# A change to a kernel

A Trainium2 kernel in Tile. Each change is traced through the code before it is run; then its result is given, and at the end why.

## The inputs

From the reference program:

~~~python
D_MODEL = 1024
BATCH = 1
SEQ = 1024
DEPTH = 1
DEC_BATCH = 1
DEC_SEQ = 512
PAST_LEN = 128
GRID_W = 64
N_MEM = 256
EPS = 1e-6
POOL_GROUPS = 4
POOL_GROUP_DIM = D_MODEL // 8
POOL_WIDTH = POOL_GROUPS * POOL_GROUP_DIM
POOL_WINDOWS = (2, 4, 8, 16)
N_HEADS = 8
N_KV_HEADS = 2
HEAD_DIM = 64
ATTN_WIDTH = N_HEADS * HEAD_DIM
KV_WIDTH = N_KV_HEADS * HEAD_DIM
AXIS_DIM = HEAD_DIM // 2
ROPE_THETA = 10000.0
Q_BLOCK = 128
N_X_HEADS = 4
X_HEAD_DIM = D_MODEL // 8
X_WIDTH = N_X_HEADS * X_HEAD_DIM
N_BRANCH = 3
BRANCH_WIDTH = 512
IN_WIDTHS = (POOL_WIDTH, POOL_WIDTH, ATTN_WIDTH, KV_WIDTH, KV_WIDTH, ATTN_WIDTH, X_WIDTH, X_WIDTH, N_BRANCH * D_MODEL)
IN_DIM = 2 * POOL_WIDTH + 2 * ATTN_WIDTH + 2 * KV_WIDTH + 2 * X_WIDTH + N_BRANCH * D_MODEL
kernel_name = "hybrid_pool_gqa_xattn_gated_encoder"
_drawn_inputs = setup_inputs
def setup_inputs(seed: int = 0) -> dict:
    key = jax.random.key(seed)
    ks = jax.random.split(key, 20)
    f32 = jnp.float32
    nrm = lambda k, shape, s: (jax.random.normal(k, shape, f32) * s).astype(f32)
    return {
        "x_prompt": nrm(ks[0], (BATCH, SEQ, D_MODEL), 1.0),
        "x_sample": nrm(ks[1], (DEC_BATCH, DEC_SEQ, D_MODEL), 1.0),
        "mem_prompt": nrm(ks[2], (BATCH, N_MEM, D_MODEL), 1.0),
        "mem_sample": nrm(ks[3], (DEC_BATCH, N_MEM, D_MODEL), 1.0),
        "ln_pre": 1.0 + nrm(ks[4], (D_MODEL,), 0.02),
        "ln_post": 1.0 + nrm(ks[5], (D_MODEL,), 0.02),
        "ln_mem": 1.0 + nrm(ks[6], (D_MODEL,), 0.02),
        "w_in": nrm(ks[7], (D_MODEL, IN_DIM), D_MODEL ** -0.5),
        "b_merge": nrm(ks[8], (N_BRANCH, D_MODEL), 0.01),
        "q_norm": 1.0 + nrm(ks[9], (HEAD_DIM,), 0.02),
        "k_norm": 1.0 + nrm(ks[10], (HEAD_DIM,), 0.02),
        "w_pool": nrm(ks[11], (POOL_GROUPS, POOL_GROUP_DIM, POOL_GROUP_DIM), POOL_GROUP_DIM ** -0.5),
        "pool_scale": 1.0 + nrm(ks[12], (POOL_WIDTH,), 0.1),
        "w_mem_kv": nrm(ks[13], (D_MODEL, 2 * X_WIDTH), D_MODEL ** -0.5),
        "w_branch": nrm(ks[14], (N_BRANCH, BRANCH_WIDTH, D_MODEL), BRANCH_WIDTH ** -0.5),
        "w_out": nrm(ks[15], (D_MODEL, D_MODEL), D_MODEL ** -0.5),
    }
def setup_inputs(seed=0):
    import zlib
    import numpy as np
    out = dict(_drawn_inputs(seed))
    spreads = {}
    factors = {'ln_pre': 2.683,
     'ln_post': 10.634,
     'ln_mem': 8.0,
     'b_merge': 23.477,
     'q_norm': 8.0,
     'k_norm': 8.0}
    for name, (base, spread) in spreads.items():
        noise = np.random.default_rng([zlib.crc32(name.encode()), seed]).standard_normal(out[name].shape)
        drawn = base * np.exp(spread * noise) if base else spread * noise
        out[name] = __import__('jax').numpy.asarray(drawn.astype(out[name].dtype))
    for name, factor in factors.items():
        out[name] = (out[name] * factor).astype(out[name].dtype)
    return out
~~~

## The kernel

This version passes the check below.

~~~python
from contextlib import ExitStack
import numpy as np
import concourse.bass as bass
import concourse.tile as tile
from concourse import mybir
from concourse._compat import with_exitstack
from concourse.masks import make_identity
F32 = mybir.dt.float32
F32R = mybir.dt.float32r
AF = mybir.ActivationFunctionType
ALU = mybir.AluOpType
AX = mybir.AxisListType
P = 128
D = 1024
KC = D // P
BLK = 512
TT = BLK // P
NH, NG, HD = 8, 2, 64
NXH, XHD, NMEM = 4, 128, 256
WINDOWS = (2, 4, 8, 16)
EPS = 1e-6
PAD = 8
OFF = dict(pool_in=0, pool_gate=512, q=1024, k=1536, v=1664, attn_gate=1792, xq=2304, x_gate=2816, merge=3328)
TILES = {}
def _name(key):
    TILES[key] = len(TILES)
for _f in ("pool_in", "pool_gate", "attn_gate", "xq", "x_gate"):
    for _c in range(4):
        _name((_f, _c))
for _n in range(3):
    for _c in range(8):
        _name(("merge", _n, _c))
for _c in range(4):
    _name(("q", _c))
for _c in range(2):
    _name(("kv", _c))
for _n in range(3):
    for _c in range(4):
        _name(("branch", _n, _c))
for _h in range(4):
    for _c in range(2):
        _name(("out", _h, _c))
for _c in range(4):
    _name(("mk", _c))
for _c in range(4):
    _name(("mv", _c))
_name(("pool", 0))
@with_exitstack
def encoder_kernel(ctx: ExitStack, tc, wt, xs, ms, cols, rows, rope, edge, ys):
    nc = tc.nc
    v, act, pool, pe = nc.vector, nc.scalar, nc.gpsimd, nc.tensor
    const = ctx.enter_context(tc.tile_pool(name="const", bufs=1))
    sb = ctx.enter_context(tc.tile_pool(name="sb", bufs=1))
    st = ctx.enter_context(tc.tile_pool(name="st", bufs=8))
    ps = ctx.enter_context(tc.tile_pool(name="ps", bufs=1, space=bass.MemoryType.PSUM))
    count = [0]
    cost = [0.0]
    def nm(s):
        count[0] += 1
        return f"{s}_{count[0]}"
    def U(dt=F32):
        return sb.tile([P, D], dt, tag="u", bufs=NU, name=nm("u"))
    def HT():
        return sb.tile([P, BLK], F32R, tag="h", bufs=2 * KC, name=nm("h"))
    def PT(dt=F32R):
        return sb.tile([P, 2048], dt, tag="pt", bufs=NPT, name=nm("pt"))
    def HU(dt=F32):
        return sb.tile([P, BLK + 2 * PAD], dt, tag="hu", bufs=NHU, name=nm("hu"))
    def RAW():
        return sb.tile([P, D], F32, tag="raw", bufs=NRAW, name=nm("raw"))
    def A(dt=F32):
        return ps.tile([P, 1024], dt, tag="A", bufs=2, name=nm("A"))
    def B(dt=F32):
        return ps.tile([P, 512], dt, tag="B", bufs=4, name=nm("B"))
    def S(n):
        return st.tile([P, n], F32, tag=f"s{n}", name=nm("s"))
    def run(g):
        for _ in g:
            pass
    def weave(main, fill, share):
        owed = 0.0
        for _ in with_cost(main):
            owed += _ * share
            while owed > 0:
                c = cost[0]
                if next(fill, fill) is fill:
                    owed = -1e30
                    break
                owed -= cost[0] - c
        run(fill)
    def with_cost(g):
        c = cost[0]
        for _ in g:
            yield cost[0] - c
            c = cost[0]
        yield cost[0] - c
    def chain(*gs):
        for g in gs:
            yield from g
    def mm(out, l, r, **k):
        cost[0] += out.free_size() / 2.4
        pe.matmul(out, l, r, **k)
    def tr(out, x, i):
        cost[0] += 107 if i is ident else 56
        pe.transpose(out, x, i[:])
    def mm3(out, l, r, first, last):
        mm(out, l[0], r[0], start=first, stop=False)
        mm(out, l[0], r[1], start=False, stop=False)
        mm(out, l[1], r[0], start=False, stop=last)
    colt = const.tile([P, 44], F32, name="colt")
    nc.sync.dma_start(colt[:], cols)
    ident = const.tile([P, P], F32, name="ident")
    make_identity(nc, ident)
    identr = const.tile([P, P], F32R, name="identr")
    v.tensor_copy(identr[:], ident[:])
    mhalf = const.tile([P, 8], F32, name="mhalf")
    v.memset(mhalf[:], -0.5)
    halo = const.tile([P, 4, PAD], F32, name="halo")
    def late_constants():
        ropet = const.tile([P, 2, 8, HD // 2], F32, name="ropet")
        nc.sync.dma_start(ropet[:].rearrange("p s t d -> p (s t d)"), rope)
        gains = const.tile([P, 2, HD], F32, name="gains")
        nc.sync.dma_start(gains[:].rearrange("p i d -> p (i d)"), rows[0:1, D:D + 128].partition_broadcast(P))
        v.tensor_scalar_mul(gains[:, 0], gains[:, 0], HD ** -0.5)
        lnpost = const.tile([P, D], F32, name="lnpost")
        nc.sync.dma_start(lnpost[:], rows[0:1, 0:D].partition_broadcast(P))
        edget = const.tile([P, 64], F32, name="edget")
        nc.sync.dma_start(edget[:], edge)
        return ropet, gains, lnpost, edget
    def lo_of(out, x, hi):
        v.tensor_tensor(out, x, hi.bitcast(F32), op=ALU.subtract)
    def weights(*key):
        raw = RAW()
        nc.sync.dma_start(raw[:], wt[TILES[key]])
        hi = sb.tile([P, D], F32R, tag="whi", bufs=NW, name=nm("whi"))
        lo = sb.tile([P, D], F32R, tag="wlo", bufs=NW, name=nm("wlo"))
        pool.tensor_scalar(hi[:], raw[:], 1.0, 1.0, op0=ALU.mult, op1=ALU.mult)
        lo_of(lo[:], raw[:], hi[:])
        return hi, lo
    def rstd_of(ss, n, scale):
        r = S(n)
        pool.tensor_scalar(r[:], ss, scale, EPS, op0=ALU.mult, op1=ALU.add)
        pool.tensor_tensor(r[:], r[:], mhalf[:, :n], op=ALU.pow)
        return r
    def norm_rows(src, first=False):
        x, xn, ss = U() if first else RAW(), U(), S(1)
        nc.sync.dma_start(x[:], src)
        act.activation(xn[:], x[:], AF.Square, accum_out=ss[:])
        r = rstd_of(ss[:], 1, 1.0 / D)
        v.tensor_scalar_mul(xn[:], x[:], r[:])
        return xn
    def split_T(src, ntok, gcol, outs):
        for k in range(KC):
            tp = B()
            for t in range(ntok // P):
                tr(tp[:, t * P:(t + 1) * P], src[t][:, k * P:(k + 1) * P], ident)
            g = colt[:, gcol + k:gcol + k + 1]
            hi, lo = outs(k)
            act.activation(hi, tp[:, :ntok], AF.Identity, scale=g)
            v.scalar_tensor_tensor(lo, tp[:, :ntok], g, hi.bitcast(F32), op0=ALU.mult, op1=ALU.subtract)
            yield
    def h_phase(src, h, first=False):
        xn = []
        for t in range(TT):
            xn.append(norm_rows(src[t * P:(t + 1) * P, :], first))
            yield
        def outs(k):
            h.append((HT(), HT()))
            return h[k][0][:], h[k][1][:]
        yield from split_T(xn, BLK, 0, outs)
    def chunk(out, w, h, n=slice(None)):
        for k in range(KC):
            s = slice(k * P, (k + 1) * P)
            mm3(out, (w[0][:, s], w[1][:, s]), (h[k][0][:, n], h[k][1][:, n]), k == 0, k == KC - 1)
            if k % 2:
                yield
    def silu(h, field, c, out):
        b = B()
        yield from chunk(b[:], weights(field, c), h)
        act.activation(out, b[:], AF.Sigmoid)
        v.tensor_tensor(out, b[:], out, op=ALU.mult)
    def silus(h, field, outs):
        for c in range(4):
            if c % 2 == 0:
                outs.append(U())
            yield from silu(h, field, c, outs[c // 2][:, (c % 2) * BLK:(c % 2 + 1) * BLK])
    def split_pair(x):
        t = PT()
        tv = t[:].rearrange("p (c s n) -> p c s n", c=2, s=2)
        xv = x.rearrange("p (c n) -> p c n", c=2)
        act.activation(tv[:, :, 0], xv, AF.Copy)
        lo_of(tv[:, :, 1], xv, tv[:, :, 0])
        return [(tv[:, c, 0], tv[:, c, 1]) for c in range(2)]
    def rope_norm(src, nt, nh, i, t0):
        n = nt * nh
        shape, hshape = [P, nt, nh, HD], [P, nt, nh, HD // 2]
        def view(x):
            return x.rearrange("p (t h d) -> p t h d", t=nt, h=nh)
        ss = S(8)
        t = U()
        qn, t2 = view(t[:, 0:n * HD]), view(t[:, 512:512 + n * HD])
        act.activation(t2, src, AF.Square)
        v.reduce_sum(ss[:, :n].rearrange("p (t h) -> p t h", t=nt), t2, axis=AX.X)
        r = rstd_of(ss[:, :n], n, 1.0 / HD)
        v.tensor_tensor(qn, src, r[:].rearrange("p (t h) -> p t h", t=nt).unsqueeze(3).broadcast_to(shape), op=ALU.mult)
        g = gains[:, i].unsqueeze(1).unsqueeze(1).broadcast_to(shape)
        pool.tensor_tensor(qn, qn, g, op=ALU.mult)
        C, Sn = [ropet[:, x, t0:t0 + nt].unsqueeze(2).broadcast_to(hshape) for x in range(2)]
        ev, od = slice(0, 32), slice(32, 64)
        v.tensor_tensor(t2[:, :, :, ev], qn[:, :, :, od], Sn, op=ALU.mult)
        v.tensor_tensor(t2[:, :, :, od], qn[:, :, :, ev], Sn, op=ALU.mult)
        for x in (ev, od):
            pool.tensor_tensor(qn[:, :, :, x], qn[:, :, :, x], C, op=ALU.mult)
        v.tensor_tensor(qn[:, :, :, ev], qn[:, :, :, ev], t2[:, :, :, ev], op=ALU.subtract)
        v.tensor_tensor(qn[:, :, :, od], qn[:, :, :, od], t2[:, :, :, od], op=ALU.add)
        return qn
    def kv_phase(h, b, kt, vt):
        a = A()
        av = a[:].rearrange("p (t n) -> p t n", t=TT)
        for half in range(2):
            w = weights("kv", half)
            for kk in range(4):
                k = half * 4 + kk
                s = slice(kk * 256, kk * 256 + 256)
                for t in range(TT):
                    ts = slice(t * P, (t + 1) * P)
                    mm3(av[:, t], (h[k][0][:, ts], h[k][1][:, ts]), (w[0][:, s], w[1][:, s]),
                        k == 0 and t % 2 == 0, k == KC - 1 and t % 2 == 1)
                yield
        vv = vt[:, b * TT:(b + 1) * TT]
        src = av[:, :, 128:256].rearrange("p t (g d) -> p t g d", g=NG)
        act.activation(vv[:, :, :, 0], src, AF.Copy)
        lo_of(vv[:, :, :, 1], src, vv[:, :, :, 0])
        rot = rope_norm(av[:, :, 0:128].rearrange("p t (g d) -> p t g d", g=NG), TT, NG, 1, b * TT)
        ss = U(F32R), U(F32R)
        dv = [s[:].rearrange("p (t g r d) -> p t g r d", t=TT, g=NG, r=2) for s in ss]
        for i in range(2):
            act.activation(dv[0][:, :, :, i], rot, AF.Copy)
            lo_of(dv[1][:, :, :, i], rot, dv[0][:, :, :, i])
        yield
        for g in range(NG):
            for s in range(2):
                tp = B(F32R)
                for t in range(TT):
                    tr(tp[:, t * P:(t + 1) * P], dv[s][:, t, g].rearrange("p r d -> p (r d)"), identr)
                act.activation(kt[g][s][:, b * BLK:(b + 1) * BLK], tp[:], AF.Copy)
            yield
    def halo_phase(h):
        b = B()
        for c in range(4):
            yield from chunk(b[:, c * PAD:(c + 1) * PAD], weights("pool_in", c), h, slice(0, PAD))
        act.activation(halo[:].rearrange("p c n -> p (c n)"), b[:, :4 * PAD], AF.Copy)
    def pool_phase(h, b, nb, out):
        raw = RAW()
        nc.sync.dma_start(raw[:, :512], wt[TILES[("pool", 0)], :, :512])
        wp = U(F32R)
        w = wp[:].rearrange("p (s n) -> p s n", s=2)
        pool.tensor_scalar(w[:, 0], raw[:, :512], 1.0, 1.0, op0=ALU.mult, op1=ALU.mult)
        lo_of(w[:, 1], raw[:, :512], w[:, 0])
        gates, mixed = [], []
        def project(c):
            gate = gates[c // 2][:, (c % 2) * BLK:(c % 2 + 1) * BLK]
            o = B()
            s = slice(c * P, (c + 1) * P)
            mm3(o[:], (w[:, 0, s], w[:, 1, s]), mixed[c], True, True)
            v.scalar_tensor_tensor(gate, o[:], colt[:, 40 + c:41 + c], gate, op0=ALU.mult, op1=ALU.mult)
            if c % 2:
                out.extend(split_pair(gates[c // 2][:]))
        for c, win in enumerate(WINDOWS):
            ut, t = HU(), HU()
            bt = B()
            yield from chunk(bt[:], weights("pool_in", c), h)
            n = BLK + 2 * PAD
            act.activation(ut[:, PAD:PAD + BLK], bt[:], AF.Copy)
            for edge_, s in ((b == 0, slice(0, PAD)), (b == nb - 1, slice(PAD + BLK, n))):
                if edge_:
                    v.memset(ut[:, s], 0.0)
                else:
                    v.tensor_copy(ut[:, s], halo[:, c])
            if b < nb - 1:
                v.tensor_copy(halo[:, c], ut[:, BLK:BLK + PAD])
            cur, width = ut, 1
            while width < win:
                v.tensor_tensor(t[:, :n - width], cur[:, :n - width], cur[:, width:n], op=ALU.add)
                cur, n, width = t, n - width, width * 2
            lo = PAD - win // 2
            f = edget[:, c * 16:c * 16 + 16]
            left, right = win // 2, win // 2 - 1
            if b == 0:
                v.tensor_tensor(t[:, lo:lo + left], t[:, lo:lo + left], f[:, :left], op=ALU.mult)
            if b == nb - 1 and right:
                e = lo + BLK
                v.tensor_tensor(t[:, e - right:e], t[:, e - right:e], f[:, 8:8 + right], op=ALU.mult)
            mix = t[:, lo:lo + BLK]
            v.scalar_tensor_tensor(mix, mix, 1.0 / win, ut[:, PAD:PAD + BLK], op0=ALU.mult, op1=ALU.subtract)
            if c % 2 == 0:
                gates.append(U())
            yield from silu(h, "pool_gate", c, gates[c // 2][:, (c % 2) * BLK:(c % 2 + 1) * BLK])
            m = U(F32R)
            mh, ml = m[:, 0:BLK], m[:, BLK:2 * BLK]
            act.activation(mh, mix, AF.Copy)
            lo_of(ml, mix, mh)
            mixed.append((mh, ml))
            if c:
                project(c - 1)
            yield
        project(3)
    def mem_phase(src, out):
        xn = [norm_rows(src[t * P:(t + 1) * P, :]) for t in range(2)]
        mt = PT(), PT()
        m = [[t[:, k * 256:(k + 1) * 256] for t in mt] for k in range(KC)]
        yield from split_T(xn, NMEM, 8, lambda k: m[k])
        mk = [sb.tile([P, 1024], F32R, tag="mkv", bufs=4, name=nm("mk")) for _ in range(2)]
        mv = [sb.tile([P, 1024], F32R, tag="mkv", bufs=4, name=nm("mv")) for _ in range(2)]
        for c in range(0, 4, 2):
            bt = B()
            for i in range(2):
                yield from chunk(bt[:, i * 256:(i + 1) * 256], weights("mk", c + i), m)
            o = slice(c * 256, c * 256 + 512)
            act.activation(mk[0][:, o], bt[:], AF.Copy)
            lo_of(mk[1][:, o], bt[:], mk[0][:, o])
        b = B(), B()
        for kk in range(4):
            w = weights("mv", kk)
            for i in range(2):
                k = kk * 2 + i
                for t in range(2):
                    ts = slice(t * P, (t + 1) * P)
                    mm3(b[t][:], (m[k][0][:, ts], m[k][1][:, ts]),
                        (w[0][:, i * 512:(i + 1) * 512], w[1][:, i * 512:(i + 1) * 512]), k == 0, k == KC - 1)
                yield
        for t in range(2):
            o = slice(t * 512, t * 512 + 512)
            act.activation(mv[0][:, o], b[t][:], AF.Copy)
            lo_of(mv[1][:, o], b[t][:], mv[0][:, o])
        out += [mk, mv]
    def q_phase(h, b, qs):
        aq = A(), A()
        for kk in range(4):
            w = weights("q", kk)
            for i in range(2):
                k = kk * 2 + i
                s = slice(i * 512, i * 512 + 512)
                for t in range(TT):
                    ts = slice(t * P, (t + 1) * P)
                    mm3(aq[t // 2][:, (t % 2) * 512:(t % 2 + 1) * 512], (h[k][0][:, ts], h[k][1][:, ts]), (w[0][:, s], w[1][:, s]), k == 0, k == KC - 1)
                yield
        ds = []
        for t in range(TT):
            src = aq[t // 2][:, (t % 2) * 512:(t % 2 + 1) * 512].rearrange("p (o h d) -> p o h d", o=1, h=NH)
            rot = rope_norm(src, 1, NH, 0, b * TT + t)
            d = U(F32R)
            dv = d[:].rearrange("p (o h s d) -> p o h s d", o=1, h=NH, s=2)
            act.activation(dv[:, :, :, 0], rot, AF.Copy)
            lo_of(dv[:, :, :, 1], rot, dv[:, :, :, 0])
            yield
            q = U(F32R)
            for i in range(2):
                tp = B(F32R)
                for hd in range(4):
                    o = (i * 4 + hd) * P
                    tr(tp[:, hd * P:(hd + 1) * P], d[:, o:o + P], identr)
                act.activation(q[:, i * 512:(i + 1) * 512], tp[:], AF.Copy)
            qs.append(q)
            yield
    def attention(qs, kt, vt, L, gates):
        nch = L // P
        units = [(jp, hd, j) for jp in range(TT // 2) for hd in range(NH) for j in range(2)]
        state = {}
        def scores(i):
            jp, hd, j = units[i]
            g = hd // (NH // NG)
            q = qs[jp * 2 + j][:, hd * P:(hd + 1) * P]
            a = A()
            for n in range(L // 512):
                ns = slice(n * 512, n * 512 + 512)
                mm(a[:, ns], q, kt[g][0][:, ns], start=True, stop=False)
                mm(a[:, ns], q, kt[g][1][:, ns], start=False, stop=True)
            mx, sm, rc = S(1), S(1), S(1)
            v.reduce_max(mx[:], a[:, :L], axis=AX.X, negate=True)
            p = U()
            act.activation(p[:, :L], a[:, :L], AF.Exp, bias=mx[:], accum_out=sm[:])
            v.reciprocal(rc[:], sm[:])
            pool.tensor_scalar(p[:, :L], p[:, :L], rc[:], 1.0, op0=ALU.mult, op1=ALU.mult)
            state[i] = p
        def turn(i):
            jp, hd, j = units[i]
            p = state.pop(i)
            if j == 0:
                state["pt", i // 2] = PT(), PT()
            pv = [t[:, :nch * 256].rearrange("p (c j n) -> p c j n", c=nch, j=2) for t in state["pt", i // 2]]
            tp = A()
            for c in range(nch):
                tr(tp[:, c * P:(c + 1) * P], p[:, c * P:(c + 1) * P], ident)
            tv = tp[:, :L].rearrange("p (c n) -> p c n", c=nch)
            act.activation(pv[0][:, :, j], tv, AF.Copy)
            lo_of(pv[1][:, :, j], tv, pv[0][:, :, j])
        def values(i):
            jp, hd, _ = units[i]
            g = hd // (NH // NG)
            pts = state.pop(("pt", i // 2))
            o = B()
            for c in range(nch):
                for s in range(2):
                    mm(o[:, :256], vt[:, c, g].rearrange("p s d -> p (s d)"), pts[s][:, c * 256:(c + 1) * 256],
                       start=(c == 0 and s == 0), stop=(c == nch - 1 and s == 1))
            r = slice((hd % 2) * 64, (hd % 2) * 64 + 64)
            ot = HU()
            act.activation(ot[r, :256], o[64:128, :256], AF.Copy)
            v.tensor_tensor(ot[r, :256], o[0:64, :256], ot[r, :256], op=ALU.add)
            c = hd // 2
            gs = gates[c // 2][r, (c % 2) * BLK + jp * 256:(c % 2) * BLK + jp * 256 + 256]
            pool.tensor_tensor(gs, gs, ot[r, :256], op=ALU.mult)
        n = len(units)
        for i in range(n + 2):
            if i < n:
                scores(i)
                yield
            if 0 <= i - 1 < n:
                turn(i - 1)
                yield
            if i >= 2 and i % 2 == 1:
                values(i - 2)
                yield
    def cross_in(h, xqs, gates):
        yield from silus(h, "x_gate", gates)
        for c in range(NXH):
            bt = B()
            yield from chunk(bt[:], weights("xq", c), h)
            xq = U(F32R)
            qh, ql = xq[:, 0:BLK], xq[:, BLK:2 * BLK]
            act.activation(qh, bt[:], AF.Copy, scale=XHD ** -0.5)
            v.scalar_tensor_tensor(ql, bt[:], XHD ** -0.5, qh.bitcast(F32), op0=ALU.mult, op1=ALU.subtract)
            xqs.append((qh, ql))
    def cross(xqs, gates, mk, mv, out):
        state = {}
        def scores(c):
            qh, ql = xqs[c]
            a = A()
            ms_ = slice(c * NMEM, (c + 1) * NMEM)
            for t in range(TT):
                ts = slice(t * P, (t + 1) * P)
                mm3(a[:, t * 256:(t + 1) * 256], (qh[:, ts], ql[:, ts]), (mk[0][:, ms_], mk[1][:, ms_]), True, True)
            mx, sm, rc = S(4), S(4), S(4)
            v.reduce_max(mx[:], a[:].rearrange("p (t n) -> p t n", t=TT), axis=AX.X, negate=True)
            p = U()
            for t in range(TT):
                ns = slice(t * 256, t * 256 + 256)
                act.activation(p[:, ns], a[:, ns], AF.Exp, bias=mx[:, t:t + 1], accum_out=sm[:, t:t + 1])
            v.reciprocal(rc[:], sm[:])
            for t in range(TT):
                ns = slice(t * 256, t * 256 + 256)
                pool.tensor_scalar(p[:, ns], p[:, ns], rc[:, t:t + 1], 1.0, op0=ALU.mult, op1=ALU.mult)
            state[c] = p
        def turn(c):
            p = state[c]
            tp = A()
            for m in range(2):
                for t in range(TT):
                    tr(tp[:, m * 512 + t * P:m * 512 + (t + 1) * P], p[:, t * 256 + m * P:t * 256 + (m + 1) * P], ident)
            pt = PT()
            act.activation(pt[:, 0:1024], tp[:], AF.Copy)
            lo_of(pt[:, 1024:2048], tp[:], pt[:, 0:1024])
            state[c] = pt
        def values(c):
            pt = state.pop(c)
            o = B()
            for m in range(2):
                s = slice(m * 512 + c * XHD, m * 512 + (c + 1) * XHD)
                mm3(o[:], (mv[0][:, s], mv[1][:, s]), (pt[:, m * 512:(m + 1) * 512], pt[:, 1024 + m * 512:1024 + (m + 1) * 512]), m == 0, m == 1)
            g = gates[c // 2][:, (c % 2) * BLK:(c % 2 + 1) * BLK]
            v.tensor_tensor(g, o[:], g, op=ALU.mult)
            if c % 2:
                out.extend(split_pair(gates[c // 2][:]))
        for i in range(NXH + 2):
            if i < NXH:
                scores(i)
                yield
            if 0 <= i - 1 < NXH:
                turn(i - 1)
                yield
            if i >= 2:
                values(i - 2)
                yield
    def merge(h, n, br, acc, merged):
        for d in range(KC):
            w = weights("branch", n, d // 2) if d % 2 == 0 else w
            lg = B()
            yield from chunk(lg[:], weights("merge", n, d), h)
            sg = HU()[:, :BLK]
            act.activation(sg, lg[:], AF.Sigmoid, bias=colt[:, 16 + n * 8 + d:17 + n * 8 + d])
            pj = B()
            for k in range(4):
                s = slice((d % 2) * 512 + k * P, (d % 2) * 512 + (k + 1) * P)
                mm3(pj[:], (w[0][:, s], w[1][:, s]), br[k], k == 0, k == 3)
            yield
            if d % 2 == 0 and len(acc) < 4:
                acc.append(U())
                fresh = True
            at = acc[d // 2][:, (d % 2) * BLK:(d % 2 + 1) * BLK]
            if n == ORDER[0]:
                v.tensor_tensor(at, pj[:], sg, op=ALU.mult)
            else:
                v.tensor_tensor(sg, pj[:], sg, op=ALU.mult)
                pool.tensor_tensor(at, at, sg, op=ALU.add)
            if n == ORDER[-1] and d % 2:
                x = acc[d // 2][:]
                mh, ml = U(F32R), U(F32R)
                act.activation(mh[:], x, AF.Copy)
                lo_of(ml[:], x, mh[:])
                for i in range(2):
                    bs = slice(i * BLK, (i + 1) * BLK)
                    merged.append((mh[:, bs], ml[:, bs]))
            yield
    def out_phase(merged, src, dst):
        y = [PT(F32) for _ in range(2)]
        yv = [t[:].rearrange("p (t n) -> p t n", t=2) for t in y]
        for qt in range(4):
            ws = [weights("out", qt, c) for c in range(2)]
            a = A()
            for t in range(TT):
                ts = slice(t * P, (t + 1) * P)
                for k in range(KC):
                    s = slice((k % 4) * 256, (k % 4) * 256 + 256)
                    w = ws[k // 4]
                    mm3(a[:, t * 256:(t + 1) * 256], (merged[k][0][:, ts], merged[k][1][:, ts]), (w[0][:, s], w[1][:, s]), k == 0, k == KC - 1)
                yield
                act.activation(yv[t // 2][:, t % 2, qt * 256:(qt + 1) * 256], a[:, t * 256:(t + 1) * 256], AF.Copy)
        for t in range(TT):
            yt = yv[t // 2][:, t % 2]
            x, o, ss = RAW(), U(), S(1)
            nc.sync.dma_start(x[:], src[t * P:(t + 1) * P, :])
            act.activation(o[:], yt, AF.Square, accum_out=ss[:])
            r = rstd_of(ss[:], 1, 1.0 / D)
            v.scalar_tensor_tensor(o[:], yt, r[:], lnpost[:], op0=ALU.mult, op1=ALU.mult)
            v.tensor_tensor(o[:], o[:], x[:], op=ALU.add)
            nc.sync.dma_start(dst[t * P:(t + 1) * P, :], o[:])
    def block(x, b):
        return x[b * BLK:(b + 1) * BLK, :]
    units = [(g, b) for g in range(len(xs)) for b in range(xs[g].shape[0] // BLK)]
    h = []
    run(h_phase(block(xs[0], xs[0].shape[0] // BLK - 1), h, True))
    ropet, gains, lnpost, edget = late_constants()
    for ui, (g, b) in enumerate(units):
        x, y = xs[g], ys[g]
        L = x.shape[0]
        nb = L // BLK
        if b == 0:
            kt = [[sb.tile([P, 1024], F32R, tag="kt", bufs=4, name=nm("kt")) for _ in range(2)] for _ in range(NG)]
            vt = sb.tile([P, 8, NG, 2, HD], F32R, tag="vt", bufs=1, name=nm("vt"))
            mem = []
            if nb > 1:
                run(kv_phase(h, 1, kt, vt))
                run(halo_phase(h))
                h = []
                weave(mem_phase(ms[g], mem), h_phase(block(x, 0), h), 0.5)
            run(kv_phase(h, b, kt, vt))
        gates = []
        run(silus(h, "attn_gate", gates))
        qs = []
        run(q_phase(h, b, qs))
        br = []
        if nb == 1:
            weave(pool_phase(h, b, nb, br), mem_phase(ms[g], mem), 0.5)
        else:
            run(pool_phase(h, b, nb, br))
        acc, merged = [], []
        weave(attention(qs, kt, vt, L, gates), merge(h, 0, br, acc, None), 0.75 * 1024 / L)
        xqs, xg = [], []
        run(cross_in(h, xqs, xg))
        br = split_pair(gates[0][:]) + split_pair(gates[1][:])
        br2 = []
        weave(cross(xqs, xg, *mem, br2), merge(h, 1, br, acc, None), 4.0)
        run(merge(h, 2, br2, acc, merged))
        if ui + 1 < len(units):
            gn, bn = units[ui + 1]
            nbn = xs[gn].shape[0] // BLK
            h = []
            weave(out_phase(merged, block(x, b), block(y, b)), h_phase(block(xs[gn], 1 if nbn > 1 else bn), h), 0.2)
        else:
            run(out_phase(merged, block(x, b), block(y, b)))
ORDER = (0, 1, 2)
NU, NRAW, NW, NPT, NHU = 13, 3, 3, 5, 6
def _pack(w_in, w_mem_kv, w_branch, w_out, w_pool):
    perm = np.concatenate([np.arange(0, HD, 2), np.arange(1, HD, 2)])
    def heads(off, n):
        return np.concatenate([off + h * HD + perm for h in range(n)])
    def fm(w, off):
        return w[:, off:off + P].reshape(KC, P, P).transpose(1, 0, 2).reshape(P, D)
    def rowsof(w, k0, nk):
        return w[k0 * P:(k0 + nk) * P].reshape(nk, P, -1).transpose(1, 0, 2).reshape(P, -1)
    wt = np.zeros((len(TILES), P, D), np.float32)
    for key, i in TILES.items():
        f = key[0]
        if f in ("pool_in", "pool_gate", "attn_gate", "xq", "x_gate"):
            wt[i] = fm(w_in, OFF[f] + key[1] * P)
        elif f == "merge":
            wt[i] = fm(w_in, OFF[f] + key[1] * D + key[2] * P)
        elif f == "q":
            wt[i] = rowsof(w_in[:, heads(OFF["q"], NH)], key[1] * 2, 2)
        elif f == "kv":
            c = np.concatenate([heads(OFF["k"], NG), np.arange(OFF["v"], OFF["v"] + P)])
            wt[i] = rowsof(w_in[:, c], key[1] * 4, 4)
        elif f == "branch":
            n, dp = key[1], key[2]
            w = w_branch[n][:, dp * 256:(dp + 1) * 256].reshape(4, P, 2, P)
            wt[i] = w.transpose(1, 2, 0, 3).reshape(P, D)
        elif f == "out":
            wt[i] = rowsof(w_out[:, key[1] * 256:(key[1] + 1) * 256], key[2] * 4, 4)
        elif f == "mk":
            wt[i] = fm(w_mem_kv, key[1] * P)
        elif f == "mv":
            wt[i] = rowsof(w_mem_kv[:, 512:], key[1] * 2, 2)
        elif f == "pool":
            wt[i, :, :512] = w_pool.transpose(1, 0, 2).reshape(P, 512)
    return wt, perm
def kernel(**inputs):
    import concourse.bacc as _bacc
    import concourse.tile as _tile
    from concourse.bass_utils import run_bass_kernel_spmd as _run
    a = {k: np.asarray(x) for k, x in inputs.items()}
    wt, perm = _pack(a["w_in"], a["w_mem_kv"], a["w_branch"], a["w_out"], a["w_pool"])
    cols = np.concatenate([a["ln_pre"].reshape(8, P).T, a["ln_mem"].reshape(8, P).T, a["b_merge"].reshape(24, P).T,
                           a["pool_scale"].reshape(4, P).T], axis=1)
    rows = np.concatenate([a["ln_post"], a["q_norm"][perm], a["k_norm"][perm]])[None]
    f = np.float32
    t = np.arange(1024)
    inv = f(10000.0) ** (-np.arange(0, 32, 2, dtype=f) / f(32))
    ang = np.concatenate([(t // 64).astype(f)[:, None] * inv, (t % 64).astype(f)[:, None] * inv], axis=-1)
    c, s = np.cos(ang), np.sin(ang)
    rope = np.stack([c, s]).reshape(2, 8, P, HD // 2).transpose(2, 0, 1, 3).reshape(P, 512)
    edge = np.ones((4, 2, 8), f)
    for g, w in enumerate(WINDOWS):
        for i in range(w // 2):
            edge[g, 0, i] = f(w) / f(i + w // 2)
        for i in range(w // 2 - 1):
            edge[g, 1, i] = f(w) / f(w - 1 - i)
    edge = np.broadcast_to(edge.reshape(1, 64), (P, 64))
    ins = {"wt": wt, "x_sample": a["x_sample"][0], "x_prompt": a["x_prompt"][0], "mem_sample": a["mem_sample"][0],
           "mem_prompt": a["mem_prompt"][0], "cols": cols, "rows": rows, "rope": rope, "edge": edge}
    ins = {k: np.ascontiguousarray(x) for k, x in ins.items()}
    nc = _bacc.Bacc("TRN2", target_bir_lowering=False, num_devices=1, dynamic_dma_scratch_size=1024)
    h = {k: nc.dram_tensor(k, x.shape, mybir.dt.from_np(x.dtype), kind="ExternalInput").ap() for k, x in ins.items()}
    y = {k: nc.dram_tensor(k, (n, D), F32, kind="ExternalOutput").ap() for k, n in (("y_sample", 512), ("y_prompt", 1024))}
    with _tile.TileContext(nc, schedule_with_timeline_sim=True) as tc:
        encoder_kernel(tc, h["wt"], [h["x_sample"], h["x_prompt"]], [h["mem_sample"], h["mem_prompt"]],
                       h["cols"], h["rows"], h["rope"], h["edge"], [y["y_sample"], y["y_prompt"]])
    r = _run(nc, [ins], core_ids=[0]).results[0]
    return r["y_prompt"][None], r["y_sample"][None]
~~~

## The check

Each version is built for the chip and then run in the instruction-level simulator with its race detector on. The run must end, and the outputs must be finite and agree with the reference within bounds. A version can fail by a data race, a semaphore race, a deadlock, NaN or inf, wrong values, a read of memory that it has not written, or a refusal by the build. The simulator fills memory that was never written with NaN and refuses most reads of bytes that still belong to an earlier tile. Tile gives a tile its slot at its first write; tiles of one tag take their slots in the order in which the code first writes them, while other ready work may be reordered; a deadlock over slots is found when the kernel is built.

## Change 1, to the kernel above

~~~diff
--- before.py
+++ after.py
@@ -60,6 +60,8 @@
         return f"{s}_{count[0]}"
     def U(dt=F32):
         return sb.tile([P, D], dt, tag="u", bufs=NU, name=nm("u"))
+    def G(dt=F32):
+        return sb.tile([P, D], dt, tag="g", bufs=NG_, name=nm("g"))
     def HT():
         return sb.tile([P, BLK], F32R, tag="h", bufs=2 * KC, name=nm("h"))
     def PT(dt=F32R):
@@ -71,7 +73,9 @@
     def A(dt=F32):
         return ps.tile([P, 1024], dt, tag="A", bufs=2, name=nm("A"))
     def B(dt=F32):
-        return ps.tile([P, 512], dt, tag="B", bufs=4, name=nm("B"))
+        return ps.tile([P, 512], dt, tag="B", bufs=2, name=nm("B"))
+    def C(dt=F32):
+        return ps.tile([P, 512], dt, tag="C", bufs=2, name=nm("C"))
     def S(n):
         return st.tile([P, n], F32, tag=f"s{n}", name=nm("s"))
     def run(g):
@@ -151,7 +155,7 @@
         return xn
     def split_T(src, ntok, gcol, outs):
         for k in range(KC):
-            tp = B()
+            tp = C()
             for t in range(ntok // P):
                 tr(tp[:, t * P:(t + 1) * P], src[t][:, k * P:(k + 1) * P], ident)
             g = colt[:, gcol + k:gcol + k + 1]
@@ -182,7 +186,7 @@
     def silus(h, field, outs):
         for c in range(4):
             if c % 2 == 0:
-                outs.append(U())
+                outs.append(G())
             yield from silu(h, field, c, outs[c // 2][:, (c % 2) * BLK:(c % 2 + 1) * BLK])
     def split_pair(x):
         t = PT()
@@ -205,12 +209,12 @@
         v.tensor_tensor(qn, src, r[:].rearrange("p (t h) -> p t h", t=nt).unsqueeze(3).broadcast_to(shape), op=ALU.mult)
         g = gains[:, i].unsqueeze(1).unsqueeze(1).broadcast_to(shape)
         pool.tensor_tensor(qn, qn, g, op=ALU.mult)
-        C, Sn = [ropet[:, x, t0:t0 + nt].unsqueeze(2).broadcast_to(hshape) for x in range(2)]
+        Cs, Sn = [ropet[:, x, t0:t0 + nt].unsqueeze(2).broadcast_to(hshape) for x in range(2)]
         ev, od = slice(0, 32), slice(32, 64)
         v.tensor_tensor(t2[:, :, :, ev], qn[:, :, :, od], Sn, op=ALU.mult)
         v.tensor_tensor(t2[:, :, :, od], qn[:, :, :, ev], Sn, op=ALU.mult)
         for x in (ev, od):
-            pool.tensor_tensor(qn[:, :, :, x], qn[:, :, :, x], C, op=ALU.mult)
+            pool.tensor_tensor(qn[:, :, :, x], qn[:, :, :, x], Cs, op=ALU.mult)
         v.tensor_tensor(qn[:, :, :, ev], qn[:, :, :, ev], t2[:, :, :, ev], op=ALU.subtract)
         v.tensor_tensor(qn[:, :, :, od], qn[:, :, :, od], t2[:, :, :, od], op=ALU.add)
         return qn
@@ -240,7 +244,7 @@
         yield
         for g in range(NG):
             for s in range(2):
-                tp = B(F32R)
+                tp = C(F32R)
                 for t in range(TT):
                     tr(tp[:, t * P:(t + 1) * P], dv[s][:, t, g].rearrange("p r d -> p (r d)"), identr)
                 act.activation(kt[g][s][:, b * BLK:(b + 1) * BLK], tp[:], AF.Copy)
@@ -253,7 +257,7 @@
     def pool_phase(h, b, nb, out):
         raw = RAW()
         nc.sync.dma_start(raw[:, :512], wt[TILES[("pool", 0)], :, :512])
-        wp = U(F32R)
+        wp = G(F32R)
         w = wp[:].rearrange("p (s n) -> p s n", s=2)
         pool.tensor_scalar(w[:, 0], raw[:, :512], 1.0, 1.0, op0=ALU.mult, op1=ALU.mult)
         lo_of(w[:, 1], raw[:, :512], w[:, 0])
@@ -294,10 +298,9 @@
             mix = t[:, lo:lo + BLK]
             v.scalar_tensor_tensor(mix, mix, 1.0 / win, ut[:, PAD:PAD + BLK], op0=ALU.mult, op1=ALU.subtract)
             if c % 2 == 0:
-                gates.append(U())
+                gates.append(G())
             yield from silu(h, "pool_gate", c, gates[c // 2][:, (c % 2) * BLK:(c % 2 + 1) * BLK])
-            m = U(F32R)
-            mh, ml = m[:, 0:BLK], m[:, BLK:2 * BLK]
+            mh, ml = HU(F32R)[:, :BLK], HU(F32R)[:, :BLK]
             act.activation(mh, mix, AF.Copy)
             lo_of(ml, mix, mh)
             mixed.append((mh, ml))
@@ -356,7 +359,7 @@
             yield
             q = U(F32R)
             for i in range(2):
-                tp = B(F32R)
+                tp = C(F32R)
                 for hd in range(4):
                     o = (i * 4 + hd) * P
                     tr(tp[:, hd * P:(hd + 1) * P], d[:, o:o + P], identr)
@@ -399,7 +402,7 @@
             jp, hd, _ = units[i]
             g = hd // (NH // NG)
             pts = state.pop(("pt", i // 2))
-            o = B()
+            o = C()
             for c in range(nch):
                 for s in range(2):
                     mm(o[:, :256], vt[:, c, g].rearrange("p s d -> p (s d)"), pts[s][:, c * 256:(c + 1) * 256],
@@ -464,7 +467,7 @@
             state[c] = pt
         def values(c):
             pt = state.pop(c)
-            o = B()
+            o = C()
             for m in range(2):
                 s = slice(m * 512 + c * XHD, m * 512 + (c + 1) * XHD)
                 mm3(o[:], (mv[0][:, s], mv[1][:, s]), (pt[:, m * 512:(m + 1) * 512], pt[:, 1024 + m * 512:1024 + (m + 1) * 512]), m == 0, m == 1)
@@ -495,7 +498,7 @@
                 mm3(pj[:], (w[0][:, s], w[1][:, s]), br[k], k == 0, k == 3)
             yield
             if d % 2 == 0 and len(acc) < 4:
-                acc.append(U())
+                acc.append(G())
                 fresh = True
             at = acc[d // 2][:, (d % 2) * BLK:(d % 2 + 1) * BLK]
             if n == ORDER[0]:
@@ -505,9 +508,12 @@
                 pool.tensor_tensor(at, at, sg, op=ALU.add)
             if n == ORDER[-1] and d % 2:
                 x = acc[d // 2][:]
-                mh, ml = U(F32R), U(F32R)
+                mh = G(F32R)
+                if d % 4 == 1:
+                    mlo = PT()
+                ml = mlo[:, (d % 4 // 2) * D:(d % 4 // 2 + 1) * D]
                 act.activation(mh[:], x, AF.Copy)
-                lo_of(ml[:], x, mh[:])
+                lo_of(ml, x, mh[:])
                 for i in range(2):
                     bs = slice(i * BLK, (i + 1) * BLK)
                     merged.append((mh[:, bs], ml[:, bs]))
@@ -580,7 +586,7 @@
         else:
             run(out_phase(merged, block(x, b), block(y, b)))
 ORDER = (0, 1, 2)
-NU, NRAW, NW, NPT, NHU = 13, 3, 3, 5, 6
+NU, NG_, NRAW, NW, NPT, NHU = 7, 6, 3, 3, 5, 6
 def _pack(w_in, w_mem_kv, w_branch, w_out, w_pool):
     perm = np.concatenate([np.arange(0, HD, 2), np.arange(1, HD, 2)])
     def heads(off, n):
@@ -642,7 +648,7 @@
     nc = _bacc.Bacc("TRN2", target_bir_lowering=False, num_devices=1, dynamic_dma_scratch_size=1024)
     h = {k: nc.dram_tensor(k, x.shape, mybir.dt.from_np(x.dtype), kind="ExternalInput").ap() for k, x in ins.items()}
     y = {k: nc.dram_tensor(k, (n, D), F32, kind="ExternalOutput").ap() for k, n in (("y_sample", 512), ("y_prompt", 1024))}
-    with _tile.TileContext(nc, schedule_with_timeline_sim=True) as tc:
+    with _tile.TileContext(nc) as tc:
         encoder_kernel(tc, h["wt"], [h["x_sample"], h["x_prompt"]], [h["mem_sample"], h["mem_prompt"]],
                        h["cols"], h["rows"], h["rope"], h["edge"], [y["y_sample"], y["y_prompt"]])
     r = _run(nc, [ins], core_ids=[0]).results[0]
~~~

### Trace

1. The hunks in order:
- New helper `G()`, tag "g", `bufs=NG_`, [128, 1024].
- `B` goes from 4 banks to 2. New `C` has tag "C" and 2 banks.
- `split_T`: `tp` moves to C.
- `silus`: its two tiles move to G.
- `rope_norm`: the local `C` becomes `Cs`.
- `kv_phase`: `tp` moves to C.
- `pool_phase`: `wp` and gates move to G. `m` is replaced by two HU tiles, `mh` and `ml`.
- `q_phase`, attention `values` and cross `values`: the PSUM tile moves to C.
- `merge`: `acc` moves to G, `mh` to G, and the low part to halves of a PT tile `mlo`.
- Counts: NU 13 to 7, NG_ = 6, the rest unchanged.
- `TileContext` loses `schedule_with_timeline_sim`.

2. Space. U and G together are 7 + 6 = 13 tiles of 4 KiB, as before. PSUM: A is 2 × 2 banks, B 2, C 2, so 8 of 8 banks. Both totals fit.

3. Names. Does `rope_norm` still shadow `C`? Both uses now read `Cs`, and it allocates no PSUM. In `merge`, `mlo` is set at d=1 and d=5 and read at d=3 and d=7. The halves are `(d % 4 // 2) * D`: 0 for d=1, 1024 for d=3, 0 for d=5, 1024 for d=7. Each is written by `lo_of(ml, x, mh[:])` before `merged` uses it. Closed.

4. HU in `pool_phase`, 6 slots. First writes: ut0, t0, mh0, ml0, ut1, t1, then mh1 and ml1. ut0 is free after `mix`, and t0 after `lo_of(ml, mix, mh)`, so mh1 and ml1 get slots. ut1 and t1 are free in the same way for ut2 and t2, and `project(0)` frees mh0 and ml0. Nothing there needs a tile written later. Closed.

5. G, 6 slots. Pool phase: attn gates 2, wp 1, pool gates 2, so 5. Merge 0: attn gates 2 plus acc 4, so 6. `cross_in` then wants two more through `silus(h, "x_gate", gates)`, while `split_pair(gates[0][:])` stands later in the code. Is that a cycle? `split_pair` needs only finished attention gates, ACT, DVE and two PT slots; it takes nothing from `cross_in`. As ready work it may run first and free the two slots. In merge 2: acc 4, then mh at d=1 and d=3 in the x gate slots, and mh at d=5 and d=7 in the slots of acc[0] and acc[1]. No cycle.

6. U, 7 slots. Attention holds 4 qs and a few p tiles; cross holds 4 xq and p tiles. Each p is freed by its own `turn`. PT, 5 slots: merge 2 holds br2 (2) and mlo (2). `out_phase` holds mlo (2) and y (2). These close.

7. B, 2 slots. Most users fill one B and evacuate it. One user holds two: `b = B(), B()` in `mem_phase`. Both are first written at kk=0, i=0, and both are read only after kk=3. Until `weights("mv", 3)` has been used, neither bank can be released.

8. Which code runs beside it? The first unit is x_sample with nb = 1, so `weave(pool_phase(...), mem_phase(...), 0.5)` applies. `pool_phase` takes B tiles for `pool_in`, `pool_gate` and `project`. With 4 banks two remained for it; with 2 none does. Can the mem side finish without the pool side? That depends on the weight tags whi and wlo, NW = 3, whose tiles are first written in code order.

9. Costs by hand, in µs. A 512-wide chunk: 8 × 3 × 512 / 2.4 = 5.12. A `project`: 0.64. Pool side emission:
- c0: 0 to 10.24. c1: 10.24 to 20.48. project(0): to 21.12.
- c2 `pool_in`: 21.12 to 26.24. c2 gate: 26.24 to 31.36. project(1): to 32.00.
- c3 `pool_in`: 32.00 to 37.12. c3 gate: 37.12 to 42.24.

Mem side: `split_T` 16 × 0.107 = 1.71; four mk chunks of 2.56 = 10.24; mv begins at 11.95, and each kk costs 2.56. At share 0.5, the mv weights are emitted at pool costs of about 23.9, 29.0, 34.1 and 39.3.

10. Resulting order of weight tiles: in2, mv0, gate2, mv1, in3, mv2, gate3, mv3. Order of B tiles: bt of c2, b[0], b[1], gate2's b, project(1)'s o, in3's bt, gate3's b. Gate3 (37.1) comes before mv3 (39.3) with about 2.1 to spare. One main step is 1.28 of cost, so stepping does not swap them.

11. Slots by hand. bt of c2 holds one bank and b[0] the other. b[1] waits until c2's remaining `pool_in` matmuls and its Copy are done, which can be scheduled ahead, then takes that bank. gate2's b is next in order and needs b[0] or b[1] released. Weight slots:
- in2, mv0 and gate2 fill three.
- mv1 takes in2's; in3 takes mv0's; mv2 takes mv1's; gate3 takes mv2's.
- Held now: gate2, in3, gate3. None can be used, because each one's matmuls write a B tile standing behind b[0] and b[1].
- mv3 needs one of these three. b[0] and b[1] need mv3.

12. Can reordering escape? mv3 cannot take a slot ahead of gate3, nor gate2's b a bank ahead of b[1], since both tags keep code order. The G, C and HU tags offer no release of B or of the weights. The cycle is closed: mv3 → gate2's weights → a B bank → b[0]/b[1] → mv3.

13. Check of the earlier path: h_phase, q_phase and kv_phase use C or A for transposes and matmuls and free each tile at once; `silus` uses one B per chunk. Nothing blocks sooner. The scheduler switch on `TileContext` does not alter the order within a tag.

14. Ranking. The double hold of B, meeting three waiting weight tiles, is met in the first unit, when slots are assigned at build. Every other place closes. The forecast is a slot deadlock reported by the build.

Verdict before the run: it deadlocks (chance of passing: 6 in 100).

### Result

The version deadlocked.

~~~text
DeadlockException: Deadlock detected!
Tile B_198_1149 (needed by I-1156, InstMatmult from kernel.py::106) is waiting for a slot of tag 'B' of pool 'ps' (bufs=2); all of that tag's slots are held by B_192_1119, B_193_1120.
Tile A_256_1431 (needed by I-1432, InstMatmult from kernel.py::106) is waiting for a slot of tag 'A' of pool 'ps' (bufs=2); all of that tag's slots are held by A_249_1394, A_255_1424.
Tile whi_223_1300 (needed by I-1302, InstTensorScalarPtr from kernel.py::141) is waiting for a slot of tag 'whi' of pool 'sb' (bufs=3); all of that tag's slots are held by whi_200_1152, whi_213_1223, whi_220_1282.
Tile raw_281_1517 (needed by I-1518, InstDMACopy from kernel.py::138) is waiting for a slot of tag 'raw' of pool 'sb' (bufs=3); all of that tag's slots are held by raw_222_1298, raw_235_1362, raw_239_1369.
If the tiles on a line above must be live at the same time, raise bufs= for their tag or give some of them another tag.
  line 651, in kernel: with _tile.TileContext(nc) as tc:
~~~

## Trying a fix

Steps 7 to 12 found this. B_192 and B_193 are `b[0]` and `b[1]`, B_198 is gate2's bank; whi_200, whi_213 and whi_220 belong to gate2, in3 and gate3, while whi_223 is mv3. Tag C is idle on the pool side, so the pair belongs there.

~~~diff
--- before.py
+++ after.py
@@ -323,5 +323,5 @@
             act.activation(mk[0][:, o], bt[:], AF.Copy)
             lo_of(mk[1][:, o], bt[:], mk[0][:, o])
-        b = B(), B()
+        b = C(), C()
         for kk in range(4):
             w = weights("mv", kk)
~~~

`pool_phase` now shares B only with the mk tile, which holds one bank, so gate2's weights can be released. The C pair follows `split_T`. For x_prompt, `h_phase` also uses C, but its 3.4 of cost is emitted before mem cost 6.8, ahead of mv at 11.95. PSUM stays at 8 banks. HU, G, U and PT recount within their slots; a missed second fault is the remaining risk. Chance of passing: 88 in 100.

The patched version passed the check.

The pass confirms that the build no longer deadlocks and that the outputs agree with the reference; the patched version was not run on a chip. The patch cures the fault: the pair leaves B and the loop is gone, with every line of the change kept. It gives up only C's freedom while mv runs, as the pair then holds both banks. The counts for HU, G, U and PT were tested together, none alone.

## Why change 1 failed

The deciding rule is printed under "The check": Tile gives a tile its slot at its first write, and tiles of one tag are first written in code order. A tile that is ready therefore cannot pass one that waits in front of it, neither in B nor among the weights.

In the first kernel B had four banks, so the pair of `mem_phase` left two for the pool side, whose weights could then be used and released.

On a chip. The build stops while the instructions are being ordered, so no program exists and nothing reaches a chip.

The trace in hindsight. The forecast was right. One statement in step 13 is false, though its conclusion stands: `q_phase` and `kv_phase` do not free each tile at once, since `aq = A(), A()` holds both A slots across four `weights("q", kk)` loads, and `a = A()` in `kv_phase` holds one across two `weights("kv", half)` loads. That is harmless, because both phases run unwoven and nothing that these tiles wait for needs another A slot. Steps 7 to 12 decided it, step 11 above all. Step 9's times recount correctly: gate3 at 37.12 and mv3 at about 39.3, and the name counts in the message confirm that order. The result bears out step 13's claim that nothing blocks sooner. The pass of the patched version closes the doubts of steps 2 to 6, since it keeps the G, U, HU and PT assignments with the same counts.

To carry over. When a tag shared by two woven generators loses slots, find any generator that holds one or more of its tiles across later weight loads. Then list the first writes of both tags in code order, and check that the last weight it needs can get a slot without the other generator's blocked tiles.
